# A change to a kernel

A Trainium2 kernel in Tile. Each change is traced through the code before it is run; then its result is given, and at the end why.

## The inputs

From the reference program:

~~~python
D_MODEL = 1024
BATCH = 1
SEQ = 2048
DEPTH = 1
ATTN_WIDTH = D_MODEL // 2
SSM_WIDTH = D_MODEL - ATTN_WIDTH
HEAD_DIM = 64
N_DIFF_HEADS = ATTN_WIDTH // (2 * HEAD_DIM)
V_DIM = 2 * HEAD_DIM
QK_WIDTH = N_DIFF_HEADS * 2 * HEAD_DIM
V_WIDTH = N_DIFF_HEADS * V_DIM
ROT_DIM = HEAD_DIM // 4
ROPE_THETA = 500000.0
Q_BLOCK = 128
SSM_GROUP = 16
N_SSM_GROUPS = SSM_WIDTH // SSM_GROUP
SSM_STATE = 64
DT_MIN = 1e-3
DT_MAX = 1e-1
IN_WIDTH = 2 * QK_WIDTH + V_WIDTH + SSM_WIDTH
D_FF = ((-(-8 * D_MODEL // 3) + 255) // 256) * 256
NORM_EPS = 1e-5
kernel_name = "hymba_s5_diffattn_layer"
~~~

The reference program's inputs, by name, type and shape:

~~~text
x: float32 [1, 2048, 1024]
positions: int32 [1, 2048]
norm1_g: float32 [1, 1024]
w_in: float32 [1, 1024, 2048]
lambda_q1: float32 [1, 64]
lambda_k1: float32 [1, 64]
lambda_q2: float32 [1, 64]
lambda_k2: float32 [1, 64]
subln_g: float32 [1, 128]
ssm_lambda_re: float32 [1, 32, 64]
ssm_lambda_im: float32 [1, 32, 64]
ssm_log_step: float32 [1, 32]
ssm_b_re: float32 [1, 32, 64, 16]
ssm_b_im: float32 [1, 32, 64, 16]
ssm_c_re: float32 [1, 32, 16, 64]
ssm_c_im: float32 [1, 32, 16, 64]
ssm_d: float32 [1, 32, 16]
ssm_w_glu: float32 [1, 512, 512]
ssm_b_glu: float32 [1, 512]
w_out: float32 [1, 1024, 1024]
norm2_g: float32 [1, 1024]
w_gate: float32 [1, 1024, 2816]
w_up: float32 [1, 1024, 2816]
w_down: float32 [1, 2816, 1024]
final_g: float32 [1024]
~~~

## The kernel

This version passes the check below. Parts that the changes do not touch are left out, as marked.

~~~python
import math
from collections import deque
from contextlib import ExitStack
import numpy as np
import concourse.bass as bass
import concourse.tile as tile
from concourse import mybir
F32 = mybir.dt.float32
F32R = mybir.dt.float32r
BF16 = mybir.dt.bfloat16
I32 = mybir.dt.int32
AF = mybir.ActivationFunctionType
ALU = mybir.AluOpType
AX = mybir.AxisListType
PSUM = bass.MemoryType.PSUM
DRAM = bass.MemoryType.DRAM
S = 2048
D = 1024
# ... lines 19 to 26 left out
BIAS = dict(dve=4.0)
FAIR = dict(dve=1.2)
LAT0 = dict(pe=0.25, dve=0.13, act=0.15, pool=0.08, sp=0.0)
MORE0 = dict(pe=dict(dve=0.17, act=0.23, pool=0.22), pool=dict(dve=0.07))
STEP = dict(dve=0.09, act=0.09, pool=0.13)
# ... lines 32 to 34 left out
SLOT = {t: i for i, t in enumerate(ORDER)}
CHUNKS = ((0, 4), (4, 8), (8, 11))
# ... lines 37 to 79 left out
def prepare(inp):
# ... lines 81 to 101 left out
    vec = [inp["norm1_g"][0].reshape(KD, 128).T, inp["norm2_g"][0].reshape(KD, 128).T,
           inp["ssm_b_glu"][0][sp].reshape(4, 128).T, inp["subln_g"][0][:, None]]
# ... lines 104 to 108 left out
    def dup(m):
        t = m.T
        return np.concatenate([t, t], 0)
    def pair(m):
        return np.concatenate([m[0::2].T, m[1::2].T], 0)
    prm = []
    ls = np.broadcast_to(inp["ssm_log_step"][0][:, None], (32, 64))
    for g in (slice(0, 16), slice(16, 32)):
        for m in (inp["ssm_lambda_re"][0], inp["ssm_lambda_im"][0], ls):
            prm += [dup(m[g]), pair(m[g])]
        prm.append(np.broadcast_to(inp["ssm_d"][0][g].T[None], (8, 16, 16)).reshape(128, 16))
# ... lines 120 to 138 left out
class Sched:
# ... lines 140 to 148 left out
    def __call__(self, engs, cost, fn, *deps, take=(), give=(), pri=0.0, size=0, stream=0, of=(), bias=BIAS):
        t = Task()
        t.engs = {engs: cost} if isinstance(engs, str) else engs
        if engs == "pe":
            t.engs = {engs: cost * 1.02}
# ... lines 154 to 159 left out
        t.at, t.of = stream, [o for o in of if o is not None]
# ... lines 161 to 237 left out
class Rec:
    def __init__(self, S, nc):
        self.S, self.real, self.pri, self.mem, self.open = S, nc, 0.0, {}, []
        self.areas, self.turned = {}, {}
        for name, eng in (("vector", "dve"), ("scalar", "act"), ("gpsimd", "pool"), ("tensor", "pe"), ("sync", "sp"),
                          ("any", "any")):
            setattr(self, name, Proxy(self, name, eng))
    @staticmethod
    def where(ap):
        size = mybir.dt.size(ap.dtype)
        dims = [tuple(d) for d in ap.ap]
        if ap.space == DRAM:
            return ap.tensor.name, ap.offset, ap.offset + sum(s * (n - 1) for s, n in dims) + 1, 0, 1
        row = dims[0][0]
        p0, lo = divmod(ap.offset, row) if row else (0, ap.offset)
        hi = lo + sum(s * (n - 1) for s, n in dims[1:]) + 1
        return ap.tensor.name, lo * size, hi * size, p0, p0 + dims[0][1]
    def note(self, aps, write):
        deps = []
        for ap in aps:
            if write and ap.space == DRAM:
                continue
            name, lo, hi, p, q = self.where(ap)
            for e in self.mem.get(name, ()):
                if (write or e[5]) and e[0] < hi and lo < e[1] and e[2] < q and p < e[3]:
                    deps.append(e[4])
        return deps
    def keep(self, task, aps, write):
        for ap in aps:
            name, lo, hi, p, q = self.where(ap)
            l = self.mem.setdefault(name, [])
            if write and ap.space != DRAM:
                l[:] = [e for e in l if not (lo <= e[0] and e[1] <= hi and p <= e[2] and e[3] <= q)]
            l.append((lo, hi, p, q, task, write))
    def users(self, *aps):
        self.flush()
# ... lines 274 to 277 left out
    def task(self, engs, calls, size=0, **k):
        outs = [o for c in calls for o in c[2]]
        ins = [i for c in calls for i in c[3]]
        turned = self.turned
        deps = {id(t): t for t in self.note(ins, False) + self.note(outs, True)
                + [turned[a.tensor.name][0] for a in ins + outs if a.tensor.name in turned]}
# ... lines 284 to 288 left out
        def fn(t):
            for name, f, _, _, args, kw in calls:
                getattr(ENGINE[t.at](self.real), f)(*map(now, args), **{n: now(x) for n, x in kw.items()})
        t = self.S(engs, 0.0, fn, *deps.values(), pri=self.pri, size=size, **k) if isinstance(engs, dict) else \
            self.S(engs[0], engs[1], fn, *deps.values(), pri=self.pri, size=size, **k)
        self.keep(t, ins, False)
        self.keep(t, outs, True)
        return t
    def flush(self):
        if self.open:
            calls, self.open = self.open, []
            self.last = self.task(("pe", sum(c[0] for c in calls)), [("", *c[1:]) for c in calls])
    @staticmethod
    def isap(x):
        return hasattr(x, "tensor") and hasattr(x, "ap")
    def call(self, eng, f, args, kw):
        isap = self.isap
        outs = [kw[n] for n in ("out", "accum_out") if isap(kw.get(n))]
        rest = [x for n, x in kw.items() if n not in ("out", "accum_out") and isap(x)]
        pos = [x for x in args if isap(x)]
        if "out" not in kw:
            outs.append(pos.pop(0))
        ins = rest + pos
        free = lambda x: math.prod(n for _, n in list(x.ap)[1:])
        n = max([free(outs[0])] + ([free(i) for i in ins] if "reduce" in f else []))
        c = ("", f, outs, ins, args, kw)
        if eng == "pe":
            cost = n / 2400.0 + 0.0035
            if f == "transpose":
                cost = 0.108
            elif kw["rhs"].dtype == F32:
                cost = max(4 * cost, 0.215)
            if self.open and (sum(x[0] for x in self.open) + cost > 1.3
                              or kw.get("start") and self.where(self.open[-1][2][0]) != self.where(outs[0])
                              or self.open[-1][2][0].tensor.name != outs[0].tensor.name):
                self.flush()
            self.open.append((cost, f, outs, ins, args, kw))
            return None
# ... lines 327 to 336 stand in the diff
            return self.task({e: cost[e] for e in ("dve", "pool")}, [c])
        return self.task((eng, cost[eng]), [c])
ENGINE = dict(dve=lambda n: n.vector, act=lambda n: n.scalar, pool=lambda n: n.gpsimd, pe=lambda n: n.tensor,
              sp=lambda n: n.sync)
class Proxy:
    def __init__(self, rec, name, eng):
        self.rec, self.eng = rec, eng
    def __getattr__(self, f):
        return lambda *a, **k: self.rec.call(self.eng, f, a, k)
def view(t, shape, dt):
    if dt != F32:
        t = t.bitcast(dt)
    if len(shape) > 2:
        names = "abcdef"[:len(shape) - 1]
        t = t.rearrange(f"p ({' '.join(names)}) -> p {' '.join(names)}", **dict(zip(names, shape[1:])))
    return t
class Area:
    def __init__(self, pool, name, n):
        self.pool, self.name, self.n = pool, name, n
        self.anew()
    def anew(self):
        self.tile = self.pool.tile([128, self.n], F32, name=self.name, tag=self.name)
        return self.tile
class Carve:
    def __init__(self, *bases):
        self.bases, self.at = list(bases), 0
    def tile(self, shape, dt=F32, name=None):
# ... lines 364 to 369 left out
        return view(self.bases[0][:, self.at - n:self.at], shape, dt)
    def ring(self, name, n, shape, dt=F32):
        return Ring(*(self.tile(shape, dt, f"{name}{i}") for i in range(n)))
class Tags:
    def __init__(self, pool):
        self.pool, self.tags = pool, {}
    def tile(self, shape, dt, name, tag=None):
# ... lines 377 to 380 left out
        return view(t[:, 0:n], shape, dt)
class K:
# ... lines 383 to 385 left out
    def split(self, h, l, src, scale=None):
        nc = self.nc
        if scale is None:
            nc.scalar.copy(out=h, in_=src)
            nc.vector.tensor_sub(out=l, in0=src, in1=h.bitcast(F32))
        else:
            nc.scalar.activation(out=h, in_=src, func=AF.Copy, scale=scale)
            nc.vector.scalar_tensor_tensor(out=l, in0=src, scalar=scale, in1=h.bitcast(F32),
                                           op0=ALU.mult, op1=ALU.subtract)
    def mm3(self, out, ah, al, bh, bl, start, stop, **k):
        nc = self.nc
        nc.tensor.matmul(out, lhsT=ah, rhs=bh, start=start, stop=False, **k)
        nc.tensor.matmul(out, lhsT=ah, rhs=bl, start=False, stop=False, **k)
        nc.tensor.matmul(out, lhsT=al, rhs=bh, start=False, stop=stop, **k)
    def exp(self, pool, out, x, shape, tag):
# ... lines 401 to 406 left out
        v.tensor_scalar(out=n, in0=n, scalar1=MAGIC, scalar2=0.0, op0=ALU.subtract, op1=ALU.add)
# ... lines 408 to 418 left out
    def reduce_angle(self, t, ang):
        v = self.nc.vector
        v.tensor_scalar(out=t, in0=ang, scalar1=1.0 / (2.0 * math.pi), scalar2=MAGIC, op0=ALU.mult, op1=ALU.add)
        v.tensor_scalar(out=t, in0=t, scalar1=MAGIC, scalar2=0.0, op0=ALU.subtract, op1=ALU.add)
        for p in TWO_PI:
            v.scalar_tensor_tensor(out=ang, in0=t, scalar=-p, in1=ang, op0=ALU.mult, op1=ALU.add)
    def sin_cos(self, s, c, ang, t):
        v, a = self.nc.vector, self.nc.scalar
        v.tensor_scalar(out=t, in0=ang, scalar1=1.0 / (2.0 * math.pi), scalar2=MAGIC, op0=ALU.mult, op1=ALU.add)
        v.tensor_scalar(out=t, in0=t, scalar1=MAGIC, scalar2=0.0, op0=ALU.subtract, op1=ALU.add)
        v.scalar_tensor_tensor(out=ang, in0=t, scalar=-6.28125, in1=ang, op0=ALU.mult, op1=ALU.add)
        v.scalar_tensor_tensor(out=ang, in0=t, scalar=6.28125 - 2.0 * math.pi, in1=ang, op0=ALU.mult, op1=ALU.add)
        v.tensor_scalar(out=ang, in0=ang, scalar1=-3.1415925, scalar2=3.1415925, op0=ALU.max, op1=ALU.min)
        a.activation(out=s, in_=ang, func=AF.Sin)
        v.tensor_scalar(out=t, in0=ang, scalar1=0.5, scalar2=0.0, op0=ALU.mult, op1=ALU.add)
        a.activation(out=c, in_=t, func=AF.Sin)
        v.tensor_tensor(out=t, in0=c, in1=c, op=ALU.mult)
        v.tensor_scalar(out=c, in0=t, scalar1=-2.0, scalar2=1.0, op0=ALU.mult, op1=ALU.add)
    def rsqrt(self, y, v, mul, add):
        g = self.nc.gpsimd
        n = v.shape[1]
        g.tensor_scalar(out=v, in0=v, scalar1=mul, scalar2=add, op0=ALU.mult, op1=ALU.add)
        g.tensor_tensor(out=y, in0=v, in1=self.mhalf[:, 0:n], op=ALU.pow)
    def setup(self, ctx):
        nc, tc, A = self.nc, self.tc, self.A
        self.S = Sched()
        self.dram = ctx.enter_context(tc.tile_pool(name="dram", bufs=1, space=DRAM))
        self.cp = ctx.enter_context(tc.tile_pool(name="cp", bufs=1))
        d = lambda n, s: self.dram.tile(s, F32, name=n, tag=n)
        self.uD = [d(f"uD{i}", [8, 128, 4, 2, 64]) for i in range(4)]
        self.qD = d("qD", [4, 8, 8, 16, 2, 256])
        self.kD = d("kD", [8, 128, S])
        self.vD = d("vD", [4, S, 2, 128])
# ... lines 452 to 458 stand in the diff
        self.hD = d("hD", [S, D])
        self.nD = d("nD", [128, KD, S])
        self.fD = d("fD", [128, 16, 2, NF // 2, 128])
        self.hC = [d(f"hC{i}", [S, D]) for i in range(len(CHUNKS) - 1)]
        cst = self.cp.tile([128, NCONST], F32, name="cst")
        nc.scalar.dma_start(out=cst, in_=A["cst"])
        self.cst = {k: cst[:, a:b] for k, (a, b) in COFF.items()}
        vec = self.cp.tile([128, 21], F32, name="vec")
        nc.scalar.dma_start(out=vec, in_=A["vec"])
        self.g1, self.g2, self.bglu, self.subg = vec[:, 0:8], vec[:, 8:16], vec[:, 16:20], vec[:, 20:21]
        self.ident = self.cst["ident"]
        ps = ctx.enter_context(tc.tile_pool(name="ps", bufs=1, space=PSUM))
        self.pairs, self.halves = [ctx.enter_context(ExitStack()) for _ in range(2)], []
        for i in range(2):
            self.halves += self.pair(i, 2)
        self.tp2 = [ps.tile([128, 512], F32, name=f"tp{i}") for i in range(2)]
        self.pv1, self.fx1 = (ps.tile([128, 512], F32, name=n) for n in ("pv", "fx"))
        big = ctx.enter_context(tc.tile_pool(name="big", bufs=1))
        self.hnb = [[Area(big, f"hn{i}{j}", n) for j, n in enumerate(HN)] for i in range(NB)]
        self.hn = []
        for x in self.hnb:
            c = Carve(*(a.tile for a in x))
            self.hn.append([[c.tile([128, 512], F32R) for _ in range(KD)] for _ in range(2)])
        self.misc = [Area(big, f"misc{i}", n) for i, n in enumerate(ROOM)]
        self.mhalf = self.cp.tile([128, 16], F32, name="mhalf")
        self.r8 = self.cp.tile([128, 16], F32, name="r8")
        nc.vector.memset(self.mhalf, -0.5)
    def pair(self, i, n):
        self.pairs[i].close()
        p = self.pairs[i].enter_context(self.tc.tile_pool(name=f"pair{i}", bufs=1, space=PSUM, side=("left", "right")[i]))
        return [p.tile([128, 1024 // n], F32, name=f"pair{i}{j}") for j in range(n)]
    def phase1(self):
# ... lines 491 to 499 left out
        xs = [p.tile([128, D]) for _ in range(5)]
        pp = Tags(Carve(misc[SC][:, 1024:2048], misc[SD]))
        late = Carve(xs[0])
        for n in ("c2", "H", "HU", "e3i"):
# ... lines 504 to 506 left out
        for i, n in enumerate(("w1", "w2")):
# ... lines 508 to 512 left out
        count = dict(raw=0, w=0, up=0, mm=0, tp=0, x=0)
# ... lines 514 to 517 left out
        def wload(key):
# ... lines 519 to 522 left out
            self.split(w[:, 0], w[:, 1], raw)
            W[key] = w
        def proj(key, b, banks=mm):
            w = W[key].rearrange("p z (k c) -> p z k c", k=KD)
            t = turn("mm", banks)
            for k in range(KD):
                self.mm3(t, w[:, 0, k], w[:, 1, k], hn[b][0][k], hn[b][1][k], k == 0, k == KD - 1)
            return t
        def ustore(i, b, t):
            z = turn("up", ups).rearrange("p (s j c) -> p s j c", s=8, j=2)
            self.split(z[:, :, 0], z[:, :, 1], bass.AP(tensor=t.tensor, offset=t.offset + 7, ap=[t.ap[0], [-1, 8], [8, 64]]))
            rec.sync.dma_start(out=self.uD[i][:, :, b].rearrange("s p j c -> p s j c"), in_=z.bitcast(F32))
        X = {}
        def norm(b, i):
            x = X[b, i] = X[b, i] if (b, i) in X else turn("x", xs)
# ... lines 538 to 540 left out
            rec.scalar.activation(out=sq, in_=x, func=AF.Square, accum_out=s[:, 0:1])
            self.rsqrt(s[:, 1:2], s[:, 0:1], 1.0 / D, EPS)
            e = rec.any if b > 1 else rec.gpsimd if i % 2 else rec.vector
            e.tensor_scalar(out=x, in0=x, scalar1=s[:, 1:2], scalar2=1.0, op0=ALU.mult, op1=ALU.mult)
        def trans(b, k):
            t = turn("tp", self.tp2 + [self.pv1, self.fx1])
            for i in range(4):
                rec.tensor.transpose(t[:, 128 * i:128 * i + 128], X[b, i][:, 128 * k:128 * k + 128], self.ident)
            self.split(hn[b][0][k], hn[b][1][k], t, scale=self.g1[:, k:k + 1])
        c = Carve(*(a.tile for a in self.hnb[3]))
        more = [c.tile([128, D]) for _ in range(8)]
# ... lines 552 to 583 left out
        self.gy = c.tile([128, 512])
# ... lines 585 to 589 left out
        rec.vector.memset(self.gy, 0.0)
        for n in ("xh", "xl"):
            rec.vector.tensor_copy(out=self.s1.tile([128, 2, 256], F32R, n)[:, :, 0:1], in_=self.gy[:, 0:2].unsqueeze(2))
# ... lines 593 to 606 left out
        def values(hf, banks):
            wload(("v", 2 * hf))
            wload(("v", 2 * hf + 1))
            for b in range(16):
                t = turn("mm", banks)[:, 0:256]
                cols = slice(128 * (b % 4), 128 * (b % 4) + 128)
                for k in range(KD):
                    w = W["v", 2 * hf + k // 4]
                    cs = slice(256 * (k % 4), 256 * (k % 4) + 256)
                    x = hn[b // 4]
                    self.mm3(t, x[0][k][:, cols], x[1][k][:, cols], w[:, 0, cs], w[:, 1, cs], k == 0, k == KD - 1)
                z = turn("up", ups)[:, 0:512].rearrange("p (h j e) -> p h j e", h=2, j=2)
                self.split(z[:, :, 0], z[:, :, 1], t.rearrange("p (h e) -> p h e", h=2))
                self.vst[hf].append(rec.sync.dma_start(
                    out=self.vD[2 * hf:2 * hf + 2, 128 * b:128 * b + 128].rearrange("h p j e -> p h (j e)"),
# ... lines 622 to 625 left out
        rot = [self.s2.tile([128, 512], F32, name="rot", tag=n) for n in ("tr", "t1", "t2", "pq")]
# ... lines 627 to 633 left out
        for b in range(NB):
# ... lines 635 to 637 left out
            for key in (("q", 0), ("k", 0)):
# ... lines 639 to 641 left out
                t2 = self.tp2[0]
                rec.tensor.matmul(t2, lhsT=self.cst["perm"], rhs=r, start=True, stop=True)
                rec.vector.tensor_tensor(out=r2, in0=t2, in1=rot[1], op=ALU.mult)
                rec.any.tensor_tensor(out=r, in0=r, in1=rot[0], op=ALU.mult)
                rec.any.tensor_tensor(out=r, in0=r, in1=r2, op=ALU.add)
# ... lines 647 to 661 left out
    def split_qk(self, key, z, src, scale=None):
        z = z.rearrange("p (c z) t -> p z c t", c=2) if key[0] == "q" else z.rearrange("p (z c) t -> p z c t", z=2)
        self.split(z[:, 0], z[:, 1], src.rearrange("p (c t) -> p c t", c=2), scale=scale)
    def small_tables(self, pp):
# ... lines 666 to 685 left out
        rec.vector.scalar_tensor_tensor(out=nlam, in0=ex[:, 1:2], scalar=-0.2, in1=ex[:, 0:1], op0=ALU.add,
                                        op1=ALU.subtract)
        small = S.join(*rec.users(tri, idb, c1.bases[0]))
        self.small = stats, fr, l1s, sss, tri, idb, ones, sg8, nlam, hb, small
    def rope_tables(self, p):
# ... lines 691 to 702 left out
        for j, z in enumerate((c, s)):
            nc.scalar.dma_start(out=self.rD[j].rearrange("d (b t) -> b d t", b=8), in_=z)
    def ssm_prep(self, pp, hf):
# ... lines 706 to 709 left out
        g0 = NG * hf
        r8 = self.r8[:, 8 * hf:8 * hf + 8]
        if True:
            t = lambda n, s=None, dt=F32: pp.tile(s or B3, dt, name=n, tag=n)
            prm = t("prm", [128, 88])
            nc.scalar.dma_start(out=prm, in_=A["prm"][:, 88 * hf:88 * hf + 88])
# ... lines 716 to 728 left out
            def trig(sn, cs, lo, hi, n, nn, a1, a2):
                sh = [128, hi - lo, nn]
                bc = lambda z: z[:, lo:hi].unsqueeze(2).to_broadcast(sh)
# ... lines 732 to 743 left out
            nc.scalar.dma_start(out=self.ED[hf][:, :, 0], in_=v2(e_c))
            nc.scalar.dma_start(out=self.ED[hf][:, :, 1], in_=v2(e_s))
# ... lines 746 to 761 left out
            for o, a, b, op in ((cr, lrr, li, ALU.add), (ci, li, lrr, ALU.subtract)):
# ... lines 763 to 775 left out
            for i, z in enumerate((b1, b2, c1, c2)):
# ... lines 777 to 784 left out
            g_.tensor_tensor(out=x2, in0=x2, in1=w1, op=ALU.subtract)
            ct = b1
            v.tensor_tensor(out=ct, in0=c1, in1=gb(sg), op=ALU.mult)
            v.tensor_scalar(out=ct, in0=ct, scalar1=-1.0, scalar2=0.0, op0=ALU.mult, op1=ALU.add)
            wps = view(self.fx1[:, 0:256], B3, F32)
            hp = pp
            for q0 in range(0, NG, 2):
                sh = [128, 2, 8, 16]
                gs = slice(q0, q0 + 2)
                go = slice(g0 + q0, g0 + q0 + 2)
                f1 = lambda z, a: z[:, gs, a:a + 8].unsqueeze(3).to_broadcast(sh)
                f2 = lambda z: z[:, gs].unsqueeze(2).to_broadcast(sh)
                V = hp.tile(sh, F32, name="V", tag="e3n")
                U = hp.tile(sh, F32, name="U", tag="e3p")
                v.tensor_tensor(out=V, in0=f1(re, 0), in1=f2(x1), op=ALU.mult)
                v.tensor_tensor(out=U, in0=f1(im, 0), in1=f2(x2), op=ALU.mult)
                v.tensor_tensor(out=V, in0=V, in1=U, op=ALU.add)
                gps = view(self.pv1[:, 0:256], [128, 2, 128], F32)
                for i in range(2):
                    vi = V[:, i].rearrange("p s h -> p (s h)")
                    nc.tensor.matmul(wps[:, q0 + i], lhsT=vi, rhs=ct[:, q0 + i], start=True, stop=True)
                    nc.tensor.transpose(gps[:, i], vi, self.ident)
                gh = view(self.gh2[q0 // 2 % 2], [128, 2, 2, 2, 128], F32R)
                self.split(gh[:, :, 0, 0], gh[:, :, 0, 1], gps)
                H_ = hp.tile(sh, F32, name="H")
                U = hp.tile(sh, F32, name="HU")
                g_.tensor_tensor(out=H_, in0=f1(re, 8), in1=f2(ct), op=ALU.mult)
# ... lines 812 to 818 stand in the diff
            wh = view(self.gh2[0][:, 0:512], [128, 2] + B3[1:], F32R)
            self.split(wh[:, 0], wh[:, 1], wt)
            nc.sync.dma_start(out=self.WD[hf][112:240], in_=wh.bitcast(F32).rearrange("p j g h -> p j (g h)"))
            w2 = pp.tile([128, 256], F32, name="w2", tag="w2")
            v.memset(w2, 0.0)
            for j in range(2):
                nc.sync.dma_start(out=self.WD[hf][0:112, j], in_=w2[0:112])
    def ssm_pair(self, n):
        nc = self.nc
        v, g_, a_ = nc.vector, nc.gpsimd, nc.scalar
        s1, s2, s3, s4 = self.s1, self.s2, self.s3[n % 2], self.s4[n % 2]
        hf, n8 = divmod(n, 8)
        u = s3.tile([128, 2, 4, 2, 64], F32R, name="su")
        for g in range(2):
# ... lines 833 to 840 stand in the diff
            for j in range(2):
                tr = s2.tile([128, 8, 4, 16], F32, name="tr")
                src = bass.AP(tensor=wd.tensor, offset=256 * j + 32 * n8, ap=[[512, 128], [16 * 512, 8], [1, 64]])
                nc.sync.dma_start(out=tr.rearrange("p s g h -> p s (g h)"), in_=src)
                g_.tensor_scalar(out=self.T[:, j].rearrange("p g s h -> p s g h"), in0=tr, scalar1=1.0, scalar2=1.0,
                                 op0=ALU.mult, op1=ALU.mult)
        T = self.T
        ed = s4.tile([128, 2, 32], F32, name="ed")
        nc.sync.dma_start(out=ed, in_=self.ED[hf][:, n8])
        C, Sn = (s4.tile([128, 16, 16], F32, name=f"E{i}") for i in range(2))
        tmp = self.etmp
        sh = [128, 16, 16]
        ca, cb = ed[:, 0, 16:32].unsqueeze(2).to_broadcast(sh), ed[:, 0, 0:16][:, None, :].to_broadcast(sh)
        sa, sb = ed[:, 1, 16:32].unsqueeze(2).to_broadcast(sh), ed[:, 1, 0:16][:, None, :].to_broadcast(sh)
        g_.tensor_tensor(out=C, in0=ca, in1=cb, op=ALU.mult)
        g_.tensor_tensor(out=tmp, in0=sa, in1=sb, op=ALU.mult)
        g_.tensor_tensor(out=C, in0=C, in1=tmp, op=ALU.subtract)
        g_.tensor_tensor(out=Sn, in0=ca, in1=sb, op=ALU.mult)
        g_.tensor_tensor(out=tmp, in0=sa, in1=cb, op=ALU.mult)
        g_.tensor_tensor(out=Sn, in0=Sn, in1=tmp, op=ALU.add)
        P3 = [128, 2, 256]
        Cb = C.rearrange("p a b -> p (a b)")[:, None, :].to_broadcast(P3)
        Sb = Sn.rearrange("p a b -> p (a b)")[:, None, :].to_broadcast(P3)
        z = view(self.pv1, P3, F32)
        for g in range(2):
            self.mm3(z[:, g], G[:, g, 0], G[:, g, 1], u[:, g, :, 0], u[:, g, :, 1], True, True)
        y = view(self.fx1, P3, F32)
        for g in range(2):
            tg = 2 * (n % 2) + g
            self.mm3(y[:, g], T[:, 0, tg], T[:, 1, tg], u[:, g, :, 0], u[:, g, :, 1], g == 0, True, skip_group_check=True)
        nc.flush()
        pq = s2.tile(P3, F32, name="pq")
        lo, hi = slice(0, 64), slice(64, 128)
        a_.copy(out=pq[lo, 0], in_=z[lo, 0])
        a_.copy(out=pq[lo, 1], in_=z[hi, 0])
        a_.copy(out=pq[hi, 0], in_=z[hi, 1])
        a_.copy(out=pq[hi, 1], in_=z[lo, 1])
# ... lines 878 to 884 stand in the diff
        for i in range(2):
            v.tensor_tensor_scan(out=pq[:, i], data0=r, data1=t1[:, i], initial=0.0, op0=ALU.mult, op1=ALU.add)
# ... lines 887 to 902 stand in the diff
    def phase2(self, upto=9):
        nc, tc, A = self.nc, self.tc, self.A
        v, g_, a_ = nc.vector, nc.gpsimd, nc.scalar
        S, rec, cp = self.S, self.rec, self.cp
        def feed(task, *what):
            def fn(t):
                for ring, tile in what:
                    ring.free.append((t.end, tile))
            S.join(task, fn=fn)
        sc, tp, pv, fx = self.sc, self.tp, self.pv, self.fx = [Ring() for _ in range(4)]
        for i in range(2):
            S.join(*rec.users(*self.halves[2 * i:2 * i + 2]), fn=lambda t, i=i: sc.free.append((t.end, self.pair(i, 1)[0])))
        for r, tiles in ((tp, self.tp2), (pv, [self.pv1]), (fx, [self.fx1])):
            for t in tiles:
                feed(S.join(*rec.users(t)), (r, t))
        P, U = [Ring(), Ring()], [Ring(), Ring()]
        qr, kr, vr, zr, Or, sqr = (Ring() for _ in range(6))
        kinds = {qr: ([128, 2, 2, 256], F32R), kr: ([128, 512], F32R), vr: ([128, 4, 2, 128], F32R),
                 zr: ([128, 2, 2, 256], F32R), Or: ([128, 512], F32), sqr: ([128, 512], F32),
                 P[0]: ([128, 1024], F32), P[1]: ([128, 1024], F32),
                 U[0]: ([128, 1024], F32), U[1]: ([128, 1024], F32)}
        for b, areas in enumerate((((qr, kr, kr, kr, kr, vr), (P[0], P[0], P[1], P[0])),
                                   ((qr, zr, kr, kr, kr, kr), (P[0], P[0], P[1], Or, Or)),
                                   ((vr, vr, vr, kr, kr), (U[0], U[0], Or, Or, sqr, Or)),
                                   ((vr, zr, vr, zr), (U[0], U[0], U[1], U[1])))):
            def room(t, b=b, areas=areas):
                for area, rings in zip(self.hnb[b], areas):
                    c = Carve(area.anew())
# ... lines 931 to 954 left out
        def scores(pri, q, kk, j, t, l1c, over):
# ... lines 956 to 960 left out
            def st(lo, hi):
                s = first[0].got[stats]
                return s[:, lo:hi]
            for ms in ((0, 1),) if L <= 512 else ((0,), (1,)):
                for ci, c0 in enumerate(range(0, lt, 1024)):
# ... lines 966 to 1005 left out
                    def exp(z, x=x, ms=ms, ci=ci, w=w, rings=rings):
                        for i, m in enumerate(ms):
                            n = 2 * m + ci
                            acc = l1c if m == 0 and not two else st(4 + n, 5 + n)
                            a_.activation(out=z.got[rings[i]][:, 0:w], in_=x.got[sc][:, 512 * i:512 * i + w],
                                          func=AF.Exp, bias=st(n, n + 1), accum_out=acc)
                        if ci:
                            a_.activation(out=st(8 + m, 9 + m), in_=st(n - 1, n), func=AF.Exp, scale=-1.0,
                                          bias=st(n, n + 1))
                            a_.activation(out=st(7, 8) if m else l1c, in_=st(3 + n, 4 + n), func=AF.Identity,
# ... lines 1016 to 1035 left out
            for c0 in range(0, lt, 512):
# ... lines 1037 to 1040 left out
                if part:
                    def scaled(y, at=at):
                        if y.at == "act":
                            a_.activation(out=at(0), in_=at(0), func=AF.Copy, scale=st(8, 9))
# ... lines 1045 to 1047 left out
                    x0 = S(dict(act=0.6, pool=0.8), 0.0, scaled, es[0], pri=pri)
# ... lines 1049 to 1056 left out
                cost = dict(pool=4.1e-3 * wd + 0.1, dve=(2.5e-3 if part else 1.6e-3) * wd + 0.1)
                pieces.append(S(cost, 0.0, mix, r, x0, pri=pri))
# ... lines 1059 to 1068 left out
        def values(pri, vv, tiles, L, O, q0, over, new):
            box, last = [], None
            for k0 in range(0, L // 128, 2):
# ... lines 1072 to 1083 left out
                def high(_, y=y):
                    a_.copy(out=y.got[zr][:, 0], in_=y.got[tp].rearrange("p (k q) -> p k q", k=2))
# ... lines 1086 to 1090 left out
                def product(w, k0=k0, y=y):
# ... lines 1092 to 1094 left out
                    for kt in range(2):
                        k = k0 + kt
                        vt = vv[k // 4].got[vr]
                        self.mm3(o, vt[:, k % 4, 0], vt[:, k % 4, 1], zz[:, 0, kt], zz[:, 1, kt], k == 0,
# ... lines 1099 to 1105 left out
            return S("act", 0.26, lambda t: a_.copy(out=(t.got[Or] if new else O())[:, q0:q0 + 256], in_=box[0][:, 0:256]),
                     last, take=[Or] if new else [], give=[(pv, first)], pri=pri)
        def subln(pri, b, h, O, owner, lo, n, dep):
            l1, ss = l1s[b], sss[b]
            hc = slice(4 * h + lo % 4, 4 * h + lo % 4 + n)
            W = 128 * n
            sq = S("act", 0.09 * n + 0.1, lambda t: a_.activation(out=t.got[sqr][:, 0:W], in_=O()[:, 0:W], func=AF.Square),
# ... lines 1113 to 1118 left out
            x = S("act", 0.1, lambda _: a_.copy(out=ss[:, hc], in_=s.got[tp][:, 0:n]), s, give=[(tp, s)], pri=pri)
# ... lines 1120 to 1133 left out
            return S("sp", 0.47, lambda _: nc.sync.dma_start(
                out=self.mixD[:, lo:lo + n, h], in_=O()[:, 0:W].rearrange("p (k t) -> p k t", k=n)), y,
# ... lines 1136 to 1138 left out
        got, owner, ends, outs, last = {}, {}, [], [], []
        with tc.manual_schedule():
            self.glu(rooms, hb)
            self.outproj(1, 0, 16, lambda i: self.glu_out[i % 8])
            for unit, (b, h, j, g) in enumerate(units):
# ... lines 1144 to 1159 left out
                if over:
                    lo, n = (2 * j, 2) if b == 1 else (4 * b, 4)
                    self.head_out[h] = subln(pri, b, h, O, owner[g], lo, n, ends)
                    if h == 3:
                        self.outproj(0, lo, lo + n, lambda i, m=[self.head_out[x] for x in range(4)]: m)
                outs += ends + ([self.head_out[h]] if over else [])
# ... lines 1166 to 1169 left out
            S.join(*outs, fn=after)
# ... lines 1171 to 1176 left out
    def either(self, n, fn, *deps, **k):
        g_, v = self.nc.gpsimd, self.nc.vector
        return self.S(dict(pool=2.2e-3 * n + 0.1, dve=1.042e-3 * n + 0.07), 0.0,
                      lambda t: fn(t, g_ if t.at == "pool" else v), *deps, **k)
    def glu(self, rooms, hb):
        nc, tc, A, S = self.nc, self.tc, self.A, self.S
        v, a_ = nc.vector, nc.scalar
# ... lines 1184 to 1206 left out
        for k2 in range(2):
# ... lines 1208 to 1211 left out
            for k in (2 * k2, 2 * k2 + 1):
                raw = lambda k=k, x=x: x.got[yr].rearrange("p a b -> p (a b)")[:, 512 * (k % 2):512 * (k % 2) + 512]
                h = S("act", 0.52, lambda _, k=k, raw=raw: a_.copy(out=self.wglu[0][:, k], in_=raw()), x, whl, pri=pri())
# ... lines 1215 to 1219 left out
        for b in range(8):
# ... lines 1221 to 1224 left out
            for c in range(2):
                cs = slice(2 * c, 2 * c + 2)
                h = S("act", 0.52, lambda t, x=x, cs=cs: a_.copy(out=t.got[hlr][:, 0, cs], in_=x.got[yr][:, cs]), x,
# ... lines 1228 to 1231 left out
            for mm in range(2):
                prev = None
                for m in range(2):
                    ms = slice(256 * mm + 128 * m, 256 * mm + 128 * m + 128)
                    for k2 in range(2):
                        def products(t, m=m, ms=ms, k2=k2, hl=hl):
                            o = t.got[fx][:, 256 * m:256 * m + 256]
                            wh, wl = self.wglu
                            for k in (2 * k2, 2 * k2 + 1):
                                self.mm3(o, wh[:, k, ms], wl[:, k, ms], hl.got[hlr][:, 0, k], hl.got[hlr][:, 1, k],
# ... lines 1242 to 1245 left out
                def gates(t, mm=mm):
                    for m in range(2):
                        a_.activation(out=t.got[grr][:, 256 * m:256 * m + 256], in_=t.got[fx][:, 256 * m:256 * m + 256],
# ... lines 1249 to 1281 left out
    def outproj(self, part, lo, hi, mixed=None):
        nc, A, S = self.nc, self.A, self.S
        v, a_, g_ = nc.vector, nc.scalar, nc.gpsimd
# ... lines 1285 to 1288 left out
        if part not in self.wts:
            self.wts[part] = [[None] * 4 for _ in range(2)]
            for c in range(4):
# ... lines 1292 to 1297 left out
                for i in range(2):
                    sc_ = 0.5 if part else 1.0
                    def high(t, i=i, x=x, own=own, c=c, sc_=sc_):
                        w = (own or t).got[wor[c]]
                        a_.activation(out=w[:, i, 0], in_=x.got[ohr][:, 512 * i:512 * i + 512], func=AF.Copy, scale=sc_)
                    h = S("act", 0.52, high, x, own, take=[] if own else [wor[c]], pri=pri())
                    own = own or h
                    d = S("dve", 0.6, lambda _, i=i, x=x, own=own, c=c, sc_=sc_: v.scalar_tensor_tensor(
                        out=own.got[wor[c]][:, i, 1], in0=x.got[ohr][:, 512 * i:512 * i + 512], scalar=sc_,
                        in1=own.got[wor[c]][:, i, 0].bitcast(F32), op0=ALU.mult, op1=ALU.subtract), h, pri=pri())
# ... lines 1308 to 1315 left out
        def operands(i):
# ... lines 1317 to 1320 left out
            mh = S("act", 0.52, lambda t: a_.copy(out=t.got[mxr][:, 0], in_=mr.got[mrr]), mr, take=[mxr], pri=pri())
# ... lines 1322 to 1328 left out
        def half(i, n, mx, hl):
            prev, own = None, None
            for k in range(4):
                d, w, wown = W[n][k]
                def products(t, own=own, k=k, w=w):
                    o = (own or t).got[fx]
                    m = mx.got[mxr]
                    ks = slice(128 * k, 128 * k + 128)
                    self.mm3(o, m[:, 0, ks], m[:, 1, ks], w()[:, 0], w()[:, 1], k == 0, k == 3)
                give = []
                if part and i == hi - 1 and k % 2:
# ... lines 1340 to 1344 left out
            ns = slice(512 * n, 512 * n + 512)
# ... lines 1346 to 1349 left out
        for i0 in range(lo, hi, step):
# ... lines 1351 to 1367 left out
    def norm2(self, i, pri, hl, sums):
        nc, S = self.nc, self.S
        v, a_, g_ = nc.vector, nc.scalar, nc.gpsimd
# ... lines 1371 to 1373 left out
        sq = S("act", 1.05, lambda t: a_.activation(
            out=self.nsq, in_=hl.got[ohr], func=AF.Square, accum_out=t.got[ysr][:, 0:1]), *sums, take=[ysr], pri=pri())
        y = S("pool", 0.75, lambda _: self.rsqrt(sq.got[ysr][:, 1:2], sq.got[ysr][:, 0:1], 1.0 / D, EPS), sq, pri=pri())
        xs = S("dve", 1.2, lambda t: v.scalar_tensor_tensor(
            out=t.got[xsr], in0=hl.got[ohr], scalar=sq.got[ysr][:, 1:2], in1=self.g2b, op0=ALU.mult, op1=ALU.mult),
            y, take=[xsr], give=[(ysr, sq)], pri=pri())
        S.join(xs, st, give=[(ohr, hl)])
        outs = []
        for n in range(2):
            def turn(t, n=n):
                for k in range(4):
                    c = 128 * (4 * n + k)
                    nc.tensor.transpose(t.got[tp][:, 128 * k:128 * k + 128], xs.got[xsr][:, c:c + 128], self.ident)
            t = S("pe", 0.43, turn, xs, take=[tp], give=[(xsr, xs)] if n else [], pri=pri(), stream=2)
            z = S(dict(act=0.48, dve=0.6), 0.0, lambda z, t=t: (a_.copy if z.at == "act" else v.tensor_copy)(
                out=z.got[nzr], in_=t.got[tp]), t, take=[nzr], give=[(tp, t)], pri=pri())
            outs.append(S("sp", 0.47, lambda _, n=n, z=z: nc.sync.dma_start(
                out=self.nD[:, 4 * n:4 * n + 4, 128 * SLOT[i]:128 * SLOT[i] + 128],
                in_=z.got[nzr].rearrange("p (k c) -> p k c", k=4)), z, give=[(nzr, z)], pri=pri(), size=262144))
        self.normed[i] = outs
# ... lines 1394 to 1430 left out
    def ffn(self):
        nc, A, S = self.nc, self.A, self.S
        v, a_, g_ = nc.vector, nc.scalar, nc.gpsimd
        Br, rawr, Ar, s1r, tm, fsr, Wb, hr = (
            self.Br, self.rawr, self.Ar, self.s1r, self.tm, self.fsr, self.Wb, self.hr)
        bank = self.fx
# ... lines 1437 to 1440 left out
        def any_(n, fn, *deps, **k):
            return S(dict(pool=2.2e-3 * n + 0.1, dve=1.042e-3 * n + 0.07), 0.0,
# ... lines 1443 to 1446 left out
        def split(dst, src, n, *deps, take=(), of=(), sign=1.0, both=False):
            if sign == 1.0:
                hf = lambda t: a_.copy(out=dst(t)[0], in_=src())
                lf = lambda t: (g_ if t.at == "pool" else v).tensor_sub(out=dst(t)[1], in0=src(),
                                                                        in1=dst(t)[0].bitcast(F32))
            else:
                hf = lambda t: a_.activation(out=dst(t)[0], in_=src(), func=AF.Copy, scale=sign)
                lf = lambda t: v.scalar_tensor_tensor(out=dst(t)[1], in0=src(), scalar=sign,
                                                      in1=dst(t)[0].bitcast(F32), op0=ALU.mult, op1=ALU.subtract)
            h = S("act", 0.88e-3 * n + 0.07, hf, *deps, take=take, of=of, pri=pri())
            cost = dict(dve=1.042e-3 * n + 0.07)
            if both and sign == 1.0:
                cost["pool"] = 2.2e-3 * n + 0.1
            return S(cost, 0.0, lf, of=[h], pri=pri(), bias=FAIR)
        def inputs(at, tiles, tmi):
            own, ends, over = [None] * 7, [[] for _ in range(7)], []
            src = self.nD.rearrange("p (a k) t -> p a k t", a=2)
            for kt in range(4):
# ... lines 1465 to 1472 left out
                def op(i, src, *deps, kt=kt):
                    dst = lambda t, i=i, kt=kt: (t.got[Br[i]][:, kt, 0], t.got[Br[i]][:, kt, 1])
                    l = split(dst, src, w, *deps, take=[] if own[i] else [Br[i]], of=[own[i]], both=True)
# ... lines 1476 to 1482 left out
                t1 = less(lambda t, q=q00: q(), q01, q00, b11, raw[0, 1])
                t2 = less(lambda t: t.got[tmi], q11, q00, t1, raw[1, 1], take=[tmi])
                q2 = lambda t2=t2: t2.got[tmi]
                l2 = op(T2, q2, t2)
                b21 = op(B21, q10, raw[1, 0])
                t3 = less(lambda t, q=q01: q(), q11, q01, t1, raw[1, 1])
                l3 = op(T3, q01, t3)
                l1 = op(T1, q00, t1)
                t4 = less(lambda t, q=q10: q(), q2, q10, t2, b21)
                l4 = op(T4, q10, t4)
                b22 = op(B22, q11, raw[1, 1])
                done = [S.join(*ds, give=[(tmi, x)]) for ds, x in (
                    ((l1, t2), raw[0, 0]), ((l3,), raw[0, 1]), ((l4,), raw[1, 0]), ((b22, t2, t3), raw[1, 1]), ((l2, t4), t2))]
                over.append(S.join(*done))
            return own, ends, over
        def operands(r, n):
            q = lambda a, b: r[a].got[rawr][:, n * b:n * b + n]
            dst = lambda t: (t.got[Ar][:, 0, 0:n], t.got[Ar][:, 1, 0:n])
            op = lambda src, *deps, sign=1.0: split(dst, src, n, *deps, take=[Ar], sign=sign)
# ... lines 1502 to 1521 left out
        def blocks(ws, B, last, finish, first=False):
            own, ends, _ = B
            def piece(i, ks, t):
                def fn(t):
                    o, a = t.got[bank], ws[i].got[Ar]
                    b = own[i].got[Br[i]]
                    for k in ks:
                        cs = slice(128 * k, 128 * k + 128)
                        self.mm3(o, a[:, 0, cs], a[:, 1, cs], b[:, k, 0], b[:, k, 1], k == 0, k == 3)
# ... lines 1531 to 1548 left out
            p1 = S("act", 0.88e-3 * w + 0.07, lambda t, x=x: a_.copy(out=t.got[tm], in_=x.got[bank]), x,
# ... lines 1550 to 1560 left out
        def hidden(bi, p, B, last, ws=None):
            sil = {}
            ws = ws or weights("w_gate", p)
            def gate(i, j, own, dep):
                t = S("act", 0.88e-3 * w + 0.1, lambda t: a_.activation(
# ... lines 1566 to 1580 left out
        def columns(p):
# ... lines 1582 to 1585 left out
            def op(src, *deps):
                return split(lambda t: (t.got[Wb][:, 0], t.got[Wb][:, 1]), src, 512, *deps, take=[Wb])
            def less(out, x, y, *deps, **k):
                return any_(512, lambda t, e: e.tensor_sub(out=out(t), in0=x(), in1=y()), *deps, pri=pri(), bias=FAIR, **k)
            new = dict(take=[tm], stream=1)
            t1 = less(lambda t: t.got[tm], q01, q00, r[0], **new)
            q1 = lambda: t1.got[tm]
            t2 = less(lambda t: t.got[tm], q11, q1, t1, r[1], **new)
            q2 = lambda: t2.got[tm]
            t3 = less(lambda t: q01(), q11, q01, t1, r[1])
            t4 = less(lambda t: t.got[tm], q2, q10, t2, **new)
            b11 = op(q00, r[0])
            l2 = op(q2, t2)
            b21 = op(q10, r[1])
            l3 = op(q01, t3)
            l1 = op(q1, t1)
            l4 = op(lambda: t4.got[tm], t4)
            b22 = op(q11, r[1])
            S.join(b11, l3, t1, give=[(rawr, r[0])])
            S.join(b21, b22, t2, t3, t4, give=[(rawr, r[1])])
            S.join(l1, t2, give=[(tm, t1)])
            S.join(l2, t4, give=[(tm, t2)])
# ... lines 1608 to 1610 left out
        def norm_out(tile, H, dep, ending):
            ss, outs = None, []
            for n in range(2):
                ns = slice(512 * n, 512 * n + 512)
                def square(t, n=n, ns=ns):
                    a_.activation(out=t.got[tm], in_=H.got[hr][:, ns], func=AF.Square,
                                  accum_out=t.got[fsr][:, n:n + 1])
# ... lines 1618 to 1620 left out
                if ending:
                    outs.append(S("dve", 0.6, lambda t, ns=ns: v.tensor_tensor(
                        out=H.got[hr][:, ns], in0=H.got[hr][:, ns], in1=fg[0].got[rawr][:, ns], op=ALU.mult),
# ... lines 1624 to 1629 left out
            product, outs, ends = outs, [], []
            for n, queue in enumerate((nc.sync, nc.scalar)):
                ns = slice(512 * n, 512 * n + 512)
                def scale(t, ns=ns, n=n):
                    h, f = H.got[hr][:, ns], t.got[fsr][:, 2:3]
# ... lines 1635 to 1637 left out
                    elif n:
                        v.tensor_scalar(out=h, in0=h, scalar1=f, scalar2=None, op0=ALU.mult)
                    else:
                        a_.activation(out=h, in_=h, func=AF.Copy, scale=f)
                y = S("act" if ending and not n else "dve", 0.6, scale, *product, of=[r], pri=pri())
                ends.append(y)
                outs.append(S("sp", 0.47, lambda _, ns=ns, queue=queue: queue.dma_start(
                    out=self.out[128 * tile:128 * tile + 128, ns], in_=H.got[hr][:, ns]), y, pri=pri(), size=262144))
            S.join(*ends, give=[(fsr, first)])
            return S.join(*outs, give=[(hr, H)])
        def rows(c, g):
            lo, hi = CHUNKS[c]
            P = hi - lo
            return operands([S("sp", 0.47, lambda t, s=s: nc.sync.dma_start(
                out=t.got[rawr][:, 0:256 * P].rearrange("p (a x) -> p a x", a=2),
                in_=self.fD[:, s, :, lo:hi].rearrange("p a k t -> p a (k t)")),
                *(kept[s, p, i] for p in range(lo, hi) for i in range(2)), take=[rawr], pri=pri(), size=131072 * P)
                for s in (2 * g, 2 * g + 1)], 128 * P)
        def down(c, g, ops, W, before, end):
            lo, hi = CHUNKS[c]
            P = hi - lo
            tiles = ORDER[2 * g:2 * g + 2]
            H = [S("sp", 0.47, lambda t, tile=tile: nc.sync.dma_start(
                out=t.got[hr], in_=(self.hC[c - 1] if c else self.hD)[128 * tile:128 * tile + 128, :]), before[tile],
                take=[hr], pri=pri(), size=524288) for tile in tiles]
            def piece(i, ks, t, on=None, after=None):
                def fn(t):
                    a = ops[i].got[Ar]
                    for k in ks:
                        x = W[k][i].got[Wb]
                        cs = slice(128 * k, 128 * k + 128)
                        self.mm3(t.got[bank], a[:, 0, cs], a[:, 1, cs], x[:, 0], x[:, 1], k == 0 and on is None,
                                 k == P - 1, skip_group_check=on is not None)
# ... lines 1671 to 1687 left out
            def place(i, j):
                return H[i].got[hr][:, 512 * j:512 * j + 512]
            def onto(i, j, x, *deps, give=()):
                return S("dve", 1.042e-3 * 512 + 0.07, lambda _: v.tensor_tensor(
                    out=place(i, j), in0=x.got[bank], in1=place(i, j), op=ALU.add), x, H[i], *deps, give=give, pri=pri())
# ... lines 1693 to 1696 left out
            p1 = S("act", 0.52, lambda t: a_.copy(out=t.got[tm], in_=x1.got[bank]), x1, take=[tm], pri=pri())
# ... lines 1698 to 1712 left out
            c12 = plus(0, 1, p1, u2, u3, H[0])
# ... lines 1714 to 1716 left out
            for i, tile, dep in ((1, tiles[1], (c21, c22)), (0, tiles[0], (c11, c12))):
                if c == len(CHUNKS) - 1:
                    last.append(norm_out(tile, H[i], dep, end and not i))
                else:
                    before[tile] = S("sp", 0.47, lambda _, i=i, tile=tile: nc.sync.dma_start(
                        out=self.hC[c][128 * tile:128 * tile + 128, :], in_=H[i].got[hr]), *dep, give=[(hr, H[i])],
                        pri=pri(), size=524288)
        last = []
        for bi, tiles in enumerate(BLOCKS):
# ... lines 1726 to 1731 left out
        before = dict(self.stored)
        for c, (lo, hi) in enumerate(CHUNKS):
            W = [columns(p) for p in range(lo, lo + 2)]
            ops = rows(c, 0)
            W += [columns(p) for p in range(lo + 2, hi)]
# ... lines 1737 to 1763 left out
~~~

## The check

Each version is built for the chip and then run in the instruction-level simulator with its race detector on. The run must end, and the outputs must be finite and agree with the reference within bounds. A version can fail by a data race, a semaphore race, a deadlock, NaN or inf, wrong values, a read of memory that it has not written, or a refusal by the build. The simulator fills memory that was never written with NaN and refuses most reads of bytes that still belong to an earlier tile. Tile gives a tile its slot at its first write; tiles of one tag take their slots in the order in which the code first writes them, while other ready work may be reordered; a deadlock over slots is found when the kernel is built.

## Change 1, to the kernel above

~~~diff
--- before.py
+++ after.py
@@ -327,10 +327,15 @@
         self.flush()
         if f == "dma_start":
             return self.task(("sp", 0.47), [c], size=math.prod(outs[0].shape) * 4)
-        cost = dict(dve=1.15e-3 * n + 0.07, act=0.88e-3 * n + (0.16 if "accum_out" in kw else 0.08),
-                    pool=(1.1e-3 if f == "tensor_scalar" else 0.3e-3 if f == "memset" else 2.3e-3) * n + 0.15)
-        if f == "tensor_tensor_scan" or outs[0].space == PSUM:
-            cost["dve"] = 2.2e-3 * n + 0.1
+        psum = [x.space == PSUM for x in (outs[0], *ins)]
+        if f == "tensor_tensor_scan" or psum[0]:
+            dve = 2.3e-3 * n + 0.03
+        elif f in ("tensor_scalar", "memset"):
+            dve = 0.75e-3 * n + 0.03
+        else:
+            dve = 1.06e-3 * n + 0.06 if any(psum) else 1.27e-3 * n + 0.02
+        cost = dict(dve=dve, act=0.87e-3 * n + (0.26 if "accum_out" in kw else 0.08),
+                    pool=(1.0e-3 if f == "tensor_scalar" else 0.3e-3 if f == "memset" else 2.0e-3) * n + 0.12)
         if kw.get("op") == ALU.pow:
             cost["pool"] += 0.25 + 0.09 * n
         if eng == "any":
@@ -452,7 +457,8 @@
         self.yD = d("yD", [8, 16, 16, 2, 256])
         self.mixD = d("mixD", [128, 16, 4, 128])
         self.sD = d("sD", [128, 8, 4, 256])
-        self.GHD = [d(f"GHD{i}", [128, 16, 2, 2, 128]) for i in range(2)]
+        self.GD = [d(f"GD{i}", [128, 16, 256]) for i in range(2)]
+        self.HD = [d(f"HD{i}", [16, 64, 2, 256]) for i in range(2)]
         self.WD = [d(f"WD{i}", [240, 2, 256]) for i in range(2)]
         self.ED = [d(f"ED{i}", [128, 8, 2, 32]) for i in range(2)]
         self.rD = d("rD", [2, 16, S])
@@ -812,7 +818,11 @@
                 g_.tensor_tensor(out=U, in0=f1(im, 8), in1=f2(c2), op=ALU.mult)
                 g_.tensor_tensor(out=H_, in0=H_, in1=U, op=ALU.subtract)
                 self.split(gh[:, :, 1, 0], gh[:, :, 1, 1], H_.rearrange("p g s h -> p g (s h)"))
-                nc.sync.dma_start(out=self.GHD[hf][:, gs], in_=gh.bitcast(F32))
+                gh = gh.bitcast(F32).rearrange("p g i z c -> p g i (z c)")
+                nc.sync.dma_start(out=self.GD[hf][:, gs], in_=gh[:, :, 0])
+                for f in range(2):
+                    nc.sync.dma_start(out=self.HD[hf][gs, :, f].rearrange("g p x -> p g x"),
+                                      in_=gh[64 * f:64 * f + 64, :, 1])
             wt = w1
             v.tensor_tensor(out=wt, in0=self.cst["dmask"][:, None, :].to_broadcast(B3), in1=gb(dd), op=ALU.mult)
             v.tensor_tensor(out=wt, in0=wt, in1=wps, op=ALU.add)
@@ -833,8 +843,9 @@
             ch = 32 * (n % 4) + 16 * g
             nc.sync.dma_start(out=u[:, g].bitcast(F32), in_=self.uD[n // 4][:, ch:ch + 16])
         G, H = (s3.tile([128, 2, 2, 128], F32R, name="s" + x) for x in "GH")
-        for i, z in enumerate((G, H)):
-            nc.sync.dma_start(out=z.bitcast(F32), in_=self.GHD[hf][:, 2 * n8:2 * n8 + 2, i])
+        nc.sync.dma_start(out=G.bitcast(F32).rearrange("p g z c -> p g (z c)"), in_=self.GD[hf][:, 2 * n8:2 * n8 + 2])
+        nc.sync.dma_start(out=H.bitcast(F32).rearrange("p f z c -> p (f z c)"),
+                          in_=self.HD[hf][2 * n8:2 * n8 + 2].rearrange("g p f x -> (g p) (f x)"))
         if n % 2 == 0:
             self.T = s1.tile([128, 2, 4, 8, 16], F32R, name="sT")
             wd = self.WD[hf]
@@ -878,7 +889,7 @@
         t1 = s2.tile(P3, F32, name="t1")
         t2 = s2.tile(P3, F32, name="t2")
         v.tensor_tensor(out=t1, in0=pq, in1=Cb, op=ALU.mult)
-        v.tensor_tensor(out=t2, in0=pq, in1=Sb, op=ALU.mult)
+        nc.any.tensor_tensor(out=t2, in0=pq, in1=Sb, op=ALU.mult)
         v.tensor_tensor(out=t1[:, 0], in0=t1[:, 0], in1=t2[:, 1], op=ALU.add)
         v.tensor_tensor(out=t1[:, 1], in0=t1[:, 1], in1=t2[:, 0], op=ALU.subtract)
         r = self.r8[:, n:n + 1].to_broadcast([128, 256])
@@ -887,16 +898,16 @@
         t1 = s2.tile(P3, F32, name="t1")
         t2 = s2.tile(P3, F32, name="t2")
         v.tensor_tensor(out=t1, in0=pq, in1=Cb, op=ALU.mult)
-        v.tensor_tensor(out=t2, in0=pq, in1=Sb, op=ALU.mult)
-        xs = view(self.tp2[1], P3, F32)
-        v.tensor_tensor(out=xs[lo, 0], in0=t1[lo, 0], in1=t2[lo, 1], op=ALU.subtract)
-        v.tensor_tensor(out=xs[hi, 1], in0=t1[hi, 0], in1=t2[hi, 1], op=ALU.subtract)
-        v.tensor_tensor(out=xs[hi, 0], in0=t1[lo, 1], in1=t2[lo, 0], op=ALU.add)
-        v.tensor_tensor(out=xs[lo, 1], in0=t1[hi, 1], in1=t2[hi, 0], op=ALU.add)
+        nc.any.tensor_tensor(out=t2, in0=pq, in1=Sb, op=ALU.mult)
+        v.tensor_tensor(out=t1[:, 0], in0=t1[:, 0], in1=t2[:, 1], op=ALU.subtract)
+        v.tensor_tensor(out=t1[:, 1], in0=t1[:, 1], in1=t2[:, 0], op=ALU.add)
         xh, xl = (s1.tile(P3, F32R, name=x) for x in ("xh", "xl"))
-        self.split(xh[:, :, 1:], xl[:, :, 1:], xs[:, :, 0:255])
+        self.split(xh[:, :, 1:], xl[:, :, 1:], t1[:, :, 0:255])
         for g in range(2):
-            self.mm3(y[:, g], H[:, g, 0], H[:, g, 1], xh[:, g], xl[:, g], False, True, skip_group_check=True)
+            r = slice(64 * g, 64 * g + 64)
+            for f in range(2):
+                x = f ^ g
+                self.mm3(y[:, g], H[r, f, 0], H[r, f, 1], xh[r, x], xl[r, x], False, f == 1, skip_group_check=True)
         gy = view(self.gy, P3, F32)
         a_.activation(out=gy, in_=y, func=AF.Gelu_apprx_tanh)
         return nc.sync.dma_start(out=self.yD[:, n].rearrange("s h g c -> s h g c"), in_=gy)
~~~

### Trace

1. The hunks in order.
- Hunk 1: new cost numbers in `Rec.call`; they touch only the modelled times that pick order and, for `any`, the engine.
- Hunk 2: `GHD` [128,16,2,2,128] becomes `GD` [128,16,256] and `HD` [16,64,2,256] in DRAM.
- Hunk 3: one store of `gh` becomes one `GD` store and two `HD` stores, from partitions 0:64 and 64:128.
- Hunk 4: the loads of `G` and `H` in `ssm_pair` read `GD` and `HD`; tiles stay [128,2,2,128] F32R.
- Hunk 5: the first `t2 = pq*Sb` moves from `v` to `nc.any`.
- Hunk 6: the second `t2` moves to `nc.any`; `xs` in PSUM `tp2[1]` goes; `t1` is updated in place; the closing `mm3` becomes two K=64 products per g into `y` (bank `fx1`).

2. Costs. `psum` is built from `outs[0]` and `ins`, all access patterns with `.space`. Dependencies come from `note`, not from costs. `nc.any` resolves through `self.task({e: cost[e] for e in ("dve", "pool")}, [c])`. Can GpSimd receive a PSUM operand? `t2` and `pq` come from `s2`, `Sb` from `s4`, all SBUF. Legal on both engines. `nc` in `ssm_pair` is the recorder, since `nc.flush()` is called on it, and `Rec` sets an `any` proxy.

3. Stores. `gh` is [p, g=2, i=2, z=2, c=128]; after the rearrange it is [p,2,2,256]. `gh[:, :, 0]` is [128,2,256], matching `GD[hf][:, gs]` [128,2,256]. `HD[hf][gs, :, f]` is [2,64,256], rearranged to [64,2,256], matching `gh[64f:64f+64, :, 1]`. So HD[g,p,f,x] = H_g[64f+p, x]. With q0 = 0, 2, ..., 14 all 16 groups and both f are written. Rebinding `gh` lasts one trip; the next trip sets `gh = view(self.gh2[...])` again. `keep` records the DRAM writes by name and range, and `note` makes the later reads depend on every overlapping write: for n8 = 0, range 0 to 65536 elements of `HD`, which covers both f stores of q0 = 0.

4. Loads. `HD[hf][2n8:2n8+2]` as "(g p) (f x)" has strides g 32768, p 512, so (g p) merges, and (f x) is 512 contiguous. The tile gets H[64g+p, f, z, c] = H_g[64f+p, z, c]: partitions of half g hold group g, and f selects which half of the original 128 rows. For n = 15: hf 1, n8 7, groups 14:16, in range. `G` gets GD[:, 2n8:2n8+2] as [128,2,256], the same bytes as before.

5. Values of the new rotation. Write t1'0 = t1[:,0] − t2[:,1] and t1'1 = t1[:,1] + t2[:,0]. The first update writes `t1[:, 0]` and reads only `t1[:,0]` and `t2`, so the second sees an untouched `t1[:, 1]`. The old `xs` was: xs[lo,0] = t1'0[lo], xs[hi,0] = t1'1[lo], xs[lo,1] = t1'1[hi], xs[hi,1] = t1'0[hi].
- Old y0 = H_0[lo]ᵀ t1'0[lo] + H_0[hi]ᵀ t1'1[lo]. New g = 0, r = lo: f 0, x 0 gives H_0[lo] with t1'0[lo]; f 1, x 1 gives H_0[hi] with t1'1[lo]. Equal.
- Old y1 = H_1[lo]ᵀ t1'1[hi] + H_1[hi]ᵀ t1'0[hi]. New g = 1, r = hi: f 0, x 1 gives H_1[lo] with t1'1[hi]; f 1, x 0 gives H_1[hi] with t1'0[hi]. Equal.
The shift `xh[:, :, 1:]` from `t1[:, :, 0:255]` is kept, and column 0 of both halves is zeroed by the `tensor_copy` from `self.gy` in `phase1`. The arithmetic matches.

6. The name `r`. The loop rebinds `r` to a slice after the scan has used the broadcast; the scan's arguments are captured at the call. Nothing later reads the old `r`.

7. Quadrants and operands. The new VectorE ops take both SBUF inputs from partition 0. `split` now reads `t1` in SBUF: ScalarE copies into `xh`, VectorE subtracts with inputs `t1` and `xh`, both starting at partition 0. In the matmuls `lhsT` and `rhs` both start at 64g, with K = 64, M = 128, N = 256, so the row position is 0 for g = 0 and 64 for g = 1.

8. Accumulation bits. All twelve new matmuls have `start=False`. Earlier, `g == 0` cleared the bank's bits once, and the T products wrote columns 0:256 and 256:512 on all 128 partitions, setting the bits. The new products add onto them. Correct.

9. The PSUM bank. `y = view(self.fx1, P3, F32)` and `fx1` is [128,512] fp32, one 2 KiB bank. `y[:, 0]` and `y[:, 1]` are disjoint columns of that bank, on all four quadrants. Before the change both g used all 128 rows of the array. Now g = 0 uses rows 0:64 and g = 1 uses rows 64:128: two row tiles writing the same bank and quadrants. Is anything ordering them?
- Trip g = 0: six matmuls, the last `H[lo,1,1]` × `xh[lo,1]` into columns 0:256.
- Trip g = 1: the first is `H[hi,0,0]` × `xh[hi,1]` into columns 256:512, directly next on TensorE.
- Between TensorE calls `Rec.call` flushes on a cost sum above 1.3, on `start` with another output place, or on a new tensor name. Each costs about 256/2400 + 0.0035 = 0.11; eleven sum to 1.21 and the twelfth would reach 1.32. So matmuls 1 to 11 are one task, and the step from matmul 6 to 7 lies inside it, with no other instruction between.
- The data of g = 1 does not depend on g = 0: different columns, the same already-written `xh`, `xl`, `H`.
- Tile gives two TensorE instructions queue order only; its bank tracking serializes pairs of different engines, and writes from different row tiles of one tiling mode into one bank and quadrant need an ordering or separate PSUM tiles.
- The Trainium skill, "TensorE: Matmul & The Clock Gate", states that matmuls in distinct row groups run concurrently, starting about 4 ns apart. Its page "PSUM — Partial Sum Buffer" states that different row tiles cannot access one bank at the same time, that software must synchronize them, and that such writes raise the collision error.
No printed line places a wait between matmul 6 and matmul 7. `skip_group_check=True` concerns the accumulation group and adds no order. The overlap occurs at n = 0 and on every later pair.

10. Removed block. Dropping `xs` removes the VectorE writes and the ScalarE/VectorE reads of `tp2[1]`; other users of that bank lose an incidental order but keep their own `note` dependencies. No semaphore is written by hand in these hunks.

11. Weighing. Layout, values, shapes and engine legality close in steps 2 to 8. One fault remains: two row tiles writing bank `fx1` back to back with only queue order, present on every schedule because matmuls 6 and 7 sit in one task. The forecast is a PSUM bank conflict at the first `ssm_pair`. The main doubt is whether the builder refuses the pair first or the detector lets it through; the printed lines do not settle that.

Verdict before the run: it fails with a data race (chance of passing: 25 in 100).

### Result

The version failed with a data race.

~~~text
PsumBankConflict: PSUM bank conflict (core 0): PE WRITE(fx_104) and the earlier PE WRITE(fx_104) both use PSUM bank 3, partitions 0-31, and nothing orders them: the earlier instruction is PE instruction #1313 and engine PE is only synchronized with PE instructions through #1229. PSUM collision: two Tensor Engine matmuls from different row tiles (stationary operands at SBUF partitions 0 and 64, tiling mode 64x128) write the same PSUM bank quadrant (partitions 0-127 and 0-127) without ordering. The PE array runs different row tiles of one tiling mode concurrently; on trn2 this is NRT error 1004 (PSUM_COLLISION) at 4 or more fp32 columns per matmul and silently wrong sums at 1-2 columns.
Prior Instruction I-2406 :  PE Matmult out=[dt.float32@fx_104_set:[[512, 128], [1, 256]]] in=[dt.float32r@misc4_1972_set+256:[[2048, 64], [1, 256]], dt.float32r@misc3_2020_set+1920:[[4096, 64], [1, 128]]] start_tensor_calc=False stop_tensor_calc=True tile_size=(64, 128) tile_position=(0, 0) 
Current Instruction I-2407 :  PE Matmult out=[dt.float32@fx_104_set+256:[[512, 128], [1, 256]]] in=[dt.float32r@misc4_1972_set+131328:[[2048, 64], [1, 256]], dt.float32r@misc3_2020_set+263680:[[4096, 64], [1, 128]]] start_tensor_calc=False stop_tensor_calc=False tile_size=(64, 128) tile_position=(64, 0) 
~~~

## Trying a fix

Step 9 found this: I-2406 and I-2407 are its matmuls 6 and 7, row tiles 0 and 64, both writing `fx_104`, PSUM bank 3, in queue order only. The repair gives each row tile its own bank; `tp2[1]`, which the removed `xs` occupied, can hold group 1.

~~~diff
--- before.py
+++ after.py
@@ -876,8 +876,8 @@
         for g in range(2):
             self.mm3(z[:, g], G[:, g, 0], G[:, g, 1], u[:, g, :, 0], u[:, g, :, 1], True, True)
-        y = view(self.fx1, P3, F32)
+        y = [self.fx1[:, 0:256], self.tp2[1][:, 0:256]]
         for g in range(2):
             tg = 2 * (n % 2) + g
-            self.mm3(y[:, g], T[:, 0, tg], T[:, 1, tg], u[:, g, :, 0], u[:, g, :, 1], g == 0, True, skip_group_check=True)
+            self.mm3(y[g], T[:, 0, tg], T[:, 1, tg], u[:, g, :, 0], u[:, g, :, 1], True, True, skip_group_check=True)
         nc.flush()
         pq = s2.tile(P3, F32, name="pq")
@@ -908,7 +908,8 @@
             for f in range(2):
                 x = f ^ g
-                self.mm3(y[:, g], H[r, f, 0], H[r, f, 1], xh[r, x], xl[r, x], False, f == 1, skip_group_check=True)
+                self.mm3(y[g], H[r, f, 0], H[r, f, 1], xh[r, x], xl[r, x], False, f == 1, skip_group_check=True)
         gy = view(self.gy, P3, F32)
-        a_.activation(out=gy, in_=y, func=AF.Gelu_apprx_tanh)
+        for g in range(2):
+            a_.activation(out=gy[:, g], in_=y[g], func=AF.Gelu_apprx_tanh)
         return nc.sync.dma_start(out=self.yD[:, n].rearrange("s h g c -> s h g c"), in_=gy)
     def phase2(self, upto=9):
~~~

Row tile 0 now writes only `fx1` and row tile 64 only `tp2[1]`, each started by its own full-height T product. Both sums sit in columns 0:256, so `note` orders them against transposes there. The risk is a left-out user of columns 256:512 alone, whose start would clear the bits of a sum held open. No PSUM tile is added, and the two activations fill all of `gy`; a pass is likely. Chance of passing: 85 in 100.

The patched version passed the check.

The run confirms that the two row tiles no longer meet in a bank, and that values and bits hold in the simulator; the patched version was not run on a chip. The patch cures the fault and adds no wait between the groups. It gives up the single activation over `y`, and holds `tp2[1]` from the T product to the activation, as `xs` did for a shorter span. The pass shows no harm from left-out users of columns 256:512, but does not list them. No other printed place needs mending.

## Why change 1 failed

The rule comes from the Trainium skill, "PSUM — Partial Sum Buffer": different row tiles may not write one bank at the same time, and software must order them.

Before the change each product into `y` spanned all 128 rows, so there was one row tile and queue order sufficed.

A chip would be harmed too: at 256 fp32 columns the skill page gives error 1004 (not run on a chip).

The trace in hindsight. Step 9 decided it, naming the exact pair: the offsets 1920 = 1536 + 384 and 263680 = 64·4096 + 1536 match `H[lo,1,1]` and `H[hi,0,0]`. The doubt in step 11 is settled: the build accepted the pair and the detector reported it. "at n = 0" is likely only, as the message does not name the trip. Step 2's "all SBUF" rested on left-out definitions of `s2` and `s4`. The patched version keeps the layout and arithmetic of steps 3 to 5, and its outputs agree with the reference in the simulator. The trace named no second fault, and the run of the patched version showed none.

To carry over. When a change puts matmuls into different row tiles, for example with operands that start at partitions 0 and 64, check which PSUM bank and quadrants each row tile writes. In one bank and quadrant, disjoint columns with queue order alone can still collide; row tiles of one tiling mode each need their own bank or quadrant, or the writes need an ordering.
